# A change to a kernel

A Trainium2 kernel in Tile. Each change is traced through the code before it is run; then its result is given, and at the end why.

## The inputs

From the reference program:

~~~python
D_MODEL = 1024
BATCH = 1
SEQ = 1024
DEPTH = 1
GRID_W = 64
CTX_LEN = 256
MLSTM_HEADS = 8
MLSTM_DH = 128
MLSTM_W = MLSTM_HEADS * MLSTM_DH
MLSTM_CHUNK = 64
GLA_HEADS = 4
GLA_DK_HEAD = 128
GLA_DV_HEAD = 256
GLA_DK = GLA_HEADS * GLA_DK_HEAD
GLA_DV = GLA_HEADS * GLA_DV_HEAD
GLA_RANK = 16
GLA_TAU = 16.0
GLA_CHUNK = 16
D_FF = 2816
ALPHA = (2.0 * DEPTH) ** 0.25
BETA = (8.0 * DEPTH) ** -0.25
EPS = 1e-5
SPLITS = (MLSTM_W, MLSTM_W, MLSTM_W, MLSTM_W, 4 * MLSTM_HEADS, GLA_DK, GLA_DK, GLA_DV, GLA_DV, 2 * GLA_RANK, D_MODEL, D_MODEL)
N_IN = sum(SPLITS)
kernel_name = 'hybrid_mlstm_gla_convglu_prefix'
_first_inputs = setup_inputs
_narrow_inputs = setup_inputs
~~~

The reference program's inputs, by name, type and shape:

~~~text
x: float32 [1, 1024, 1024]
c: float32 [1, 1024]
ctx: float32 [1, 256, 1024]
c_ctx: float32 [1024]
w_mod: float32 [1, 1024, 6144]
b_mod: float32 [1, 6144]
w_in: float32 [1, 1024, 9280]
b_in: float32 [1, 9280]
conv_qk: float32 [1, 3, 2048]
gla_gate_w_fwd: float32 [1, 16, 512]
gla_gate_b_fwd: float32 [1, 512]
gla_gate_w_bwd: float32 [1, 16, 512]
gla_gate_b_bwd: float32 [1, 512]
mlstm_norm_g: float32 [1, 1024]
gla_norm_g: float32 [1, 1024]
w_branch_mlstm: float32 [1, 1024, 1024]
w_branch_gla: float32 [1, 1024, 1024]
w_out: float32 [1, 1024, 1024]
ln1_g: float32 [1, 1024]
ln1_b: float32 [1, 1024]
w_up: float32 [1, 1024, 5632]
b_up: float32 [1, 5632]
ffn_conv_w: float32 [1, 3, 3, 2816]
ffn_conv_b: float32 [1, 2816]
w_down: float32 [1, 2816, 1024]
b_down: float32 [1, 1024]
ln2_g: float32 [1, 1024]
ln2_b: float32 [1, 1024]
~~~

## The kernel

This version passes the check below. Parts that the changes do not touch are left out, as marked.

~~~python
from contextlib import ExitStack
import concourse.bass as bass
import concourse.tile as tile
from concourse import mybir
F32 = mybir.dt.float32
F32R = mybir.dt.float32r
I32 = mybir.dt.int32
U8 = mybir.dt.uint8
AF = mybir.ActivationFunctionType
ALU = mybir.AluOpType
PSUM = bass.MemoryType.PSUM
DRAM = bass.MemoryType.DRAM
P = 128
D = 1024
SEQ = 1024
CTX = 256
KD = D // P
D_FF = 2816
NF = D_FF // P
GRID_W = 64
ROWS = SEQ // GRID_W
MH = 8
GH = 4
O_QM, O_KM, O_VM, O_OM, O_GM = 0, 1024, 2048, 3072, 4096
O_QG, O_KG, O_VG, O_ZG, O_RG, O_GA, O_GB = 4128, 4640, 5152, 6176, 7200, 7232, 8256
ALPHA = 2.0 ** 0.25
EPS = 1e-5
QS = 128.0 ** -0.5
TAU = 16.0
NEG = -1e30
N_RES = 10
def layer_kernel(ctx, tc, I, out, dbg=None):
    nc = tc.nc
    V, A, G, T, SY = nc.vector, nc.scalar, nc.gpsimd, nc.tensor, nc.sync
    I = {n: (a[0] if n not in ("x", "c", "ctx", "c_ctx") else a) for n, a in I.items()}
    x, cx = I["x"][0], I["ctx"][0]
    w_in, b_in = I["w_in"], I["b_in"]
    cst = ctx.enter_context(tc.tile_pool(name="cst", bufs=1))
    stg = ctx.enter_context(tc.tile_pool(name="stg", bufs=1))
    ub = ctx.enter_context(tc.tile_pool(name="ub", bufs=1))
    sl = ctx.enter_context(tc.tile_pool(name="sl", bufs=1))
    ps = ctx.enter_context(tc.tile_pool(name="ps", bufs=2, space=PSUM))
    dr = ctx.enter_context(tc.tile_pool(name="dr", bufs=1, space=DRAM))
    cnt = [0]
    def nm(s):
        cnt[0] += 1
        return f"{s}_{cnt[0]}"
    def pt(tag, shape):
        return ps.tile(shape, F32, tag=tag, name=nm(tag))
    half = {}
    def slot(i, shape, dt=F32):
        if i in (8, 9, 10, 11):
            n = 1
            for w in shape[1:]:
                n *= w
            tag = "kk" if i < 10 else "qq"
            if i % 2 == 0:
                half[tag] = sl.tile([P, 2, n], dt, tag=tag, name=nm(tag))
            v = half[tag][0:shape[0], i % 2, :]
            return v if len(shape) == 2 else v.rearrange("p (a b) -> p a b", b=shape[2])
        return sl.tile(shape, dt, tag=f"s{i}", name=nm(f"s{i}"))
    def ubt(i, shape, dt=F32):
        return ub.tile(shape, dt, tag=f"u{i}", name=nm(f"u{i}"))
    def drt(name, shape, dt=F32):
        return dr.tile(shape, dt, tag=name, name=name)
    def tap(name, t):
        if dbg is not None and name in dbg:
            SY.dma_start(dbg[name], t)
    scn = ExitStack()
    sc = scn.enter_context(tc.tile_pool(name="scn", bufs=1))
    A.preload_act_table_set("natural_log_exp_and_others")
    ident = cst.tile([P, P], F32, name="ident")
    ones = cst.tile([P, 1], F32, name="ones")
    V.memset(ones[:], 1.0)
    zero = cst.tile([P, 1], F32, name="zero")
    V.memset(zero[:], 0.0)
    ti = slot(0, [P, P], I32)
    si = slot(1, [P, P], I32)
    xi = slot(2, [P, P], I32)
    df = slot(3, [P, P])
    xf = slot(4, [P, P])
    tf = slot(5, [P, P])
    G.iota(ti[:], pattern=[[1, P]], base=0, channel_multiplier=0)
    G.iota(si[:], pattern=[[0, P]], base=0, channel_multiplier=1)
    V.tensor_tensor(df[:], ti[:], si[:], op=ALU.subtract)
    V.tensor_scalar(ident[:], df[:], 0.0, None, op0=ALU.is_equal)
    pk0 = [(I["c"][0], 8), (I["c_ctx"], 8), (I["b_mod"][0:2048], 16)]
    pk = [(I["b_up"], 44), (I["ffn_conv_b"], 22)]
    pk2 = [(b_in[O_QM:O_QM + 1024], 8), (b_in[O_KM:O_KM + 1024], 8), (b_in[O_OM:O_OM + 1024], 8),
           (b_in[O_QG:O_QG + 512], 4), (b_in[O_KG:O_KG + 512], 4), (b_in[O_ZG:O_ZG + 1024], 8),
           (b_in[O_GA:O_GA + 1024], 8), (b_in[O_GB:O_GB + 1024], 8),
           (I["mlstm_norm_g"], 8), (I["gla_norm_g"], 8),
           (I["conv_qk"][0], 16), (I["conv_qk"][1], 16), (I["conv_qk"][2], 16),
           (I["gla_gate_b_fwd"], 4), (I["gla_gate_b_bwd"], 4)]
    def pack(items, name, pool):
        n = sum(w for _, w in items)
        rows = slot({"col0": 6, "colA": 6, "colB": 7, "colC": 6, "colD": 7}[name], [P, P])
        r = 0
        for ap, w in items:
            SY.dma_start(rows[r:r + w, :], ap.rearrange("(a b) -> a b", b=P))
            r += w
        p = pt("pt", [P, P])
        T.transpose(p[:, 0:n], rows[0:n, :], ident[0:n, 0:n])
        col = pool.tile([P, n], F32, name=name)
        V.tensor_copy(col[:], p[:, 0:n])
        return col
    col0 = pack(pk0, "col0", cst)
    sC = cst.tile([P, KD, 2], F32, name="sC")
    cc = col0[:, 0:16].rearrange("p (s k) -> p k s", s=2)
    sig = cst.tile([P, KD, 2], F32, name="sig")
    A.activation(sig[:], cc, AF.Exp, scale=-1.0)
# ... lines 112 to 122 left out
    XS = [10, 11, 12, 13, 14, 15, 4, 5]
# ... lines 124 to 140 left out
    mcol = cst.tile([P, 16, 2], F32, name="mcol")
    V.tensor_tensor(mcol[:], mp[:], col0[:, 16:32].unsqueeze(2).to_broadcast([P, 16, 2]), op=ALU.add)
    V.tensor_scalar(mcol[:, 8:16, :], mcol[:, 8:16, :], 1.0, None, op0=ALU.add)
    colB = pack(pk2, "colB", cst)
    colA = pack(pk, "colA", cst)
    cw = [I["ffn_conv_w"][a, b] for a in range(3) for b in range(3)]
    colC = pack([(a, 22) for a in cw[:5]], "colC", cst)
    colD = pack([(a, 22) for a in cw[5:]], "colD", cst)
    def convw(tap_, f):
        t = colC if tap_ < 5 else colD
        i = (tap_ if tap_ < 5 else tap_ - 5) * 22 + f
        return t[:, i:i + 1]
    bup = colA[:, 0:44]
    cb = colA[:, 44:66]
    c_qm, c_km, c_om, c_qg, c_kg, c_zg, c_ga, c_gb, c_nm, c_ng = 0, 8, 16, 24, 28, 32, 40, 48, 56, 64
    c_cv, c_gwf, c_gwb = 72, 120, 124
    def cB(i):
        return colB[:, i:i + 1]
# ... lines 159 to 161 left out
    ngb = cst.tile([P, 8], F32, name="ngb")
# ... lines 163 to 165 left out
    for j in range(3):
        o = c_cv + 16 * j
        V.tensor_scalar(colB[:, o:o + 8], colB[:, o:o + 8], 0.5 * QS, None, op0=ALU.mult)
        V.tensor_scalar(colB[:, o + 8:o + 16], colB[:, o + 8:o + 16], 0.5, None, op0=ALU.mult)
    V.tensor_tensor(xi[:], ti[:], si[:], op=ALU.bitwise_xor)
    V.tensor_copy(xf[:], xi[:])
    lmask = sc.tile([P, 7, P], U8, name="lmask")
    for l in range(7):
        h = 1 << l
        V.tensor_scalar(tf[:], xf[:], float(2 * h), None, op0=ALU.is_lt)
        V.scalar_tensor_tensor(lmask[:, l, :], xf[:], float(h), tf[:], op0=ALU.is_ge, op1=ALU.mult)
    diag2 = sc.tile([P, P], F32, name="diag2")
    V.tensor_scalar(diag2[:], df[:], 0.0, 2.0, op0=ALU.is_equal, op1=ALU.mult)
    rmask = sc.tile([P, 2, P], F32, name="rmask")
    V.tensor_scalar(rmask[:, 0, :], df[:], 0.0, NEG, op0=ALU.is_lt, op1=ALU.mult)
    V.tensor_scalar(rmask[:, 1, :], df[:], 0.0, NEG, op0=ALU.is_gt, op1=ALU.mult)
    def rsqrt(y, v, tmp):
        V.tensor_scalar(y.bitcast(I32), v.bitcast(I32), -0.5, float(0x5F3759DF), op0=ALU.mult, op1=ALU.add)
        for _ in range(3):
            V.scalar_tensor_tensor(tmp, y, -0.5, y, op0=ALU.mult, op1=ALU.mult)
            V.tensor_tensor(tmp, tmp, v, op=ALU.mult)
            V.scalar_tensor_tensor(y, tmp, 1.5, y, op0=ALU.add, op1=ALU.mult)
    def split(hi, lo, src, eng=G):
        A.activation(hi, src, AF.Copy)
        eng.tensor_tensor(lo, src, hi.bitcast(F32), op=ALU.subtract)
    def wload(segs, nk=KD, k0=0, eng=G, into=None):
        parts = []
        for k4 in range(0, nk, 2):
            n = min(2, nk - k4)
            raw = stg.tile([P, 2, 256], F32, tag="raw", name=nm("raw"), bufs=4)
            r0 = (k0 + k4) * P
            wid = 0
            for src, c0, w, dst in segs:
                SY.dma_start(raw[:, 0:n, dst:dst + w],
                             src[r0:r0 + n * P, c0:c0 + w].rearrange("(k p) c -> p k c", p=P))
                wid = max(wid, dst + w)
            if into is None:
                hi = stg.tile([P, 2, 256], F32R, tag="whi", name=nm("whi"), bufs=6)
                lo = stg.tile([P, 2, 256], F32R, tag="wlo", name=nm("wlo"), bufs=6)
            else:
                hi, lo = (t[k4 // 4][:, k4 % 4:k4 % 4 + 2, :] for t in into)
            split(hi[:, 0:n, 0:wid], lo[:, 0:n, 0:wid], raw[:, 0:n, 0:wid], eng)
            parts.append((hi, lo))
        def w(k, c, n):
            hi, lo = parts[k // 2]
            return hi[:, k % 2, c:c + n], lo[:, k % 2, c:c + n]
        return w
    def mm3(p, lhs, rhs, nk=KD):
        for k in range(nk):
            lh, ll = lhs(k)
            rh, rl = rhs(k)
            T.matmul(p, lh, rh, start=k == 0, stop=False)
            T.matmul(p, lh, rl, start=False, stop=False)
            T.matmul(p, ll, rh, start=False, stop=k == nk - 1)
# ... lines 220 to 223 left out
    utmp = [0]
    def make_u(srcs, k, hi, lo, s):
        n = len(srcs) * P
        p = pt("pa", [P, 512])
        for j, t in enumerate(srcs):
            T.transpose(p[:, j * P:(j + 1) * P], t[:, k * P:(k + 1) * P], ident[:])
        utmp[0] ^= 1
        u = slot(6 + utmp[0], [P, 512])
        A.activation(u[:, 0:n], p[:, 0:n], AF.Identity, scale=mcol[:, 8 + k, s:s + 1], bias=mcol[:, k, s:s + 1])
        V.tensor_copy(hi, u[:, 0:n])
        V.scalar_tensor_tensor(lo, hi.bitcast(F32), -1.0, u[:, 0:n], op0=ALU.mult, op1=ALU.add)
    for nb in range(2):
# ... lines 236 to 239 left out
    def u_blk(b):
        if b < 2:
            return lambda k: (uh[k][:, b * 512:b * 512 + 512], ul[k][:, b * 512:b * 512 + 512])
        return lambda k: (cuh[k // 4][:, k % 4, :], cul[k // 4][:, k % 4, :])
    def u_tok(t):
        if t < 8:
            return lambda k: (uh[k][:, t * P:(t + 1) * P], ul[k][:, t * P:(t + 1) * P])
        o = (t - 8) * P
        return lambda k: (cuh[k // 4][:, k % 4, o:o + P], cul[k // 4][:, k % 4, o:o + P])
    BW = [512, 512, 256]
    def proj(w, c, b):
        p = pt("pj", [P, 512])
        mm3(p[:, 0:BW[b]], lambda k: w(k, c, P), u_blk(b))
        return p
    raw = slot(14, [P, KD, P])
    G.memset(raw[:], 0.0)
    gb = sc.tile([P, 1], F32, name="gb")
    G.memset(gb[:], 0.0)
    for src, n, row in [(O_GM, 8, 64), (O_GM + 8, 8, 96), (O_GM + 16, 8, 0), (O_GM + 24, 8, 32),
                        (O_RG, 16, 16), (O_RG + 16, 16, 48)]:
# ... lines 260 to 264 left out
    L = SEQ + CTX
    gr = slot(6, [P, L])
    ir = slot(7, [64, L])
    for b in range(3):
        p = proj(lambda k, c, n: (ghi[:, k, :], glo[:, k, :]), 0, b)
        of = 0 if b == 2 else CTX + b * 512
# ... lines 271 to 274 left out
    gw = sc.tile([64, 512], F32, name="gw")
    G.memset(gw[:], 0.0)
    SY.dma_start(gw[16:32, :], I["gla_gate_w_fwd"])
    SY.dma_start(gw[48:64, :], I["gla_gate_w_bwd"])
    la_d = [[drt(f"la{d}{h}", [P, L]) for h in range(GH)] for d in range(2)]
    z = 0
    for h in range(GH):
        for d in range(2):
            for b in range(3):
# ... lines 284 to 286 left out
                T.matmul(p[:, 0:n], gw[32 * d:32 * d + 32, h * P:(h + 1) * P], gr[32 * d:32 * d + 32, o:o + n],
                         start=True, stop=True)
                bias = cB((c_gwf if d == 0 else c_gwb) + h)
                t = slot(12 + z, [P, 512])
                m = slot((14, 5)[z], [P, 512])
                z ^= 1
                V.tensor_scalar(m[:, 0:n], p[:, 0:n], bias, 0.0, op0=ALU.add, op1=ALU.min)
                V.scalar_tensor_tensor(t[:, 0:n], m[:, 0:n], 2.0, p[:, 0:n], op0=ALU.mult, op1=ALU.subtract)
                A.activation(t[:, 0:n], t[:, 0:n], AF.Exp, bias=ngb[:, 4 * d + h:4 * d + h + 1])
                A.activation(t[:, 0:n], t[:, 0:n], AF.Ln, bias=ones[:])
                G.tensor_tensor(m[:, 0:n], m[:, 0:n], t[:, 0:n], op=ALU.subtract)
                SY.dma_start(la_d[d][h][:, b * 512:b * 512 + n], m[:, 0:n])
    F = gr[0:64, :]
    lf = slot(8, [64, L])
    mm = slot(9, [64, L])
    bb = slot(15, [64, L])
    rs = slot(4, [64, L])
    A.activation(lf[:], F, AF.Abs)
    A.activation(lf[:], lf[:], AF.Exp, scale=-1.0)
    A.activation(lf[:], lf[:], AF.Ln, bias=ones[0:64, :])
    V.tensor_scalar(bb[:], F, 0.0, None, op0=ALU.min)
    V.tensor_tensor(lf[:], bb[:], lf[:], op=ALU.subtract)
    V.tensor_tensor_scan(mm[0:32, :], lf[0:32, :], ir[0:32, :], 0.0, ALU.add, ALU.max)
    V.tensor_tensor_scan(mm[32:64, ::-1], lf[32:64, ::-1], ir[32:64, ::-1], 0.0, ALU.add, ALU.max)
    G.memset(rs[:], 1.0)
    G.memset(rs[0:32, ::P], 0.0)
    G.memset(rs[32:64, P - 1::P], 0.0)
    V.tensor_tensor_scan(bb[0:32, :], rs[0:32, :], lf[0:32, :], 0.0, ALU.mult, ALU.add)
    V.tensor_tensor_scan(bb[32:64, ::-1], rs[32:64, ::-1], lf[32:64, ::-1], 0.0, ALU.mult, ALU.add)
    ra = ir
    V.tensor_tensor(ra[:], ir[:], bb[:], op=ALU.subtract)
    rr = bb
    V.tensor_tensor(rr[:], bb[:], mm[:], op=ALU.subtract)
    rr3 = rr[:].rearrange("p (j t) -> p j t", t=P)
    mm3_ = mm[:].rearrange("p (j t) -> p j t", t=P)
    ra3 = ra[:].rearrange("p (j t) -> p j t", t=P)
    wk = slot(6, [64, L])
    wk3 = wk[:].rearrange("p (j t) -> p j t", t=P)
    V.tensor_tensor(wk3[0:32], ra3[0:32], rr3[0:32, :, P - 1:P].to_broadcast([32, 10, P]), op=ALU.add)
    V.tensor_tensor(wk3[32:64], ra3[32:64], rr3[32:64, :, 0:1].to_broadcast([32, 10, P]), op=ALU.add)
    A.activation(wk[:], wk[:], AF.Exp)
    re = lf
    re3 = re[:].rearrange("p (j t) -> p j t", t=P)
    V.tensor_tensor(re3[0:32, 1:10], rr3[0:32, 1:10], mm3_[0:32, 0:9, P - 1:P].to_broadcast([32, 9, P]), op=ALU.add)
    V.tensor_tensor(re3[32:64, 0:9], rr3[32:64, 0:9], mm3_[32:64, 1:10, 0:1].to_broadcast([32, 9, P]), op=ALU.add)
    dec = sc.tile([64, 10], F32, name="dec")
    G.memset(dec[:], 0.0)
    A.activation(dec[0:32, 1:10], re3[0:32, 1:10, P - 1], AF.Exp)
    A.activation(dec[32:64, 0:9], re3[32:64, 0:9, 0], AF.Exp)
    A.activation(mm[:], mm[:], AF.Exp, scale=-1.0)
    rr_d = [drt(f"rr{d}", [MH, SEQ]) for d in range(2)]
    re_d = [drt(f"re{d}", [MH, SEQ]) for d in range(2)]
    dec_d = drt("dec_d", [2, MH * 10])
    for d in range(2):
        o = CTX if d == 0 else 0
        SY.dma_start(rr_d[d][:], rr[32 * d:32 * d + 8, o:o + SEQ])
        SY.dma_start(re_d[d][:], re[32 * d:32 * d + 8, o:o + SEQ])
        SY.dma_start(dec_d[d:d + 1, :].rearrange("o (h j) -> (o h) j", h=MH), dec[32 * d:32 * d + 8, :])
    decb = sc.tile([P, 2, MH, 10], F32, name="decb")
    SY.dma_start(decb[:].rearrange("p d h j -> p d (h j)"),
                 dec_d[:].unsqueeze(0).to_broadcast([P, 2, MH * 10]))
    tabs = []
    for name, src in (("ta", ra), ("twk", wk), ("tem", mm)):
        tb = sc.tile([P, 10, 2, 8], F32, name=name)
        for j0, n in ((0, 8), (8, 2)):
            p = pt("pt", [P, 8, 64])
            for j in range(n):
                T.transpose(p[:, j, :], src[:, (j0 + j) * P:(j0 + j + 1) * P], ident[0:64, 0:64])
            V.tensor_copy(tb[:, j0:j0 + n], p[:, 0:n].rearrange("p j (d r) -> p j d r", d=2)[:, :, :, 0:8])
        tabs.append(tb)
    ta, twk, tem = tabs
    def jx(d, c):
        return c if d else (c + 2 if c < 8 else c - 8)
    def vbias(off):
        t = sc.tile([P, 256], F32, tag="vb", name=nm("vb"), bufs=2)
        SY.dma_start(t[:], b_in[off:off + 256].unsqueeze(0).to_broadcast([P, 256]))
        return t
    hg_d = [drt(f"hg{j}", [P, SEQ]) for j in range(8)]
    hm_d = [drt(f"hm{j}", [P, SEQ]) for j in range(8)]
    tha_d = [drt(f"tha{j}", [P, SEQ]) for j in range(8)]
    thb_d = [drt(f"thb{j}", [P, SEQ]) for j in range(8)]
    def gate_block(dst, off, cb0, j2):
        w = wload([(w_in, off + j2 * 256, 256, 0)])
        for e in range(2):
            j = 2 * j2 + e
            for b in range(2):
                p = proj(w, e * P, b)
                t = sc.tile([P, 512], F32, tag="gt", name=nm("gt"), bufs=2)
                A.activation(t[:], p[:], AF.Tanh, scale=0.5, bias=cB(cb0 + j))
                SY.dma_start(dst[j][:, b * 512:b * 512 + 512], t[:])
    def gla_proj(h):
        w = wload([(w_in, O_QG + h * P, P, 0), (w_in, O_KG + h * P, P, P)])
        q = slot(0, [P, SEQ])
        k = slot(1, [P, L])
        for b in range(2):
            p = proj(w, 0, b)
            A.activation(q[:, b * 512:b * 512 + 512], p[:], AF.Identity, scale=QS, bias=cB(c_qg + h))
        for b in range(3):
            p = proj(w, P, b)
            A.activation(k[:, b * 512:b * 512 + BW[b]], p[:, 0:BW[b]], AF.Identity, bias=cB(c_kg + h))
        vb = vbias(O_VG + h * 256)
        w = wload([(w_in, O_VG + h * 256, 256, 0)])
        vs = [slot(2 + 2 * (h % 2) + i, [P, 5, 256]) for i in range(2)]
        for t0 in range(0, 10, 2):
            p = pt("pj", [P, 2, 256])
            for i in range(2):
                mm3(p[:, i, :], u_tok(t0 + i), lambda k: w(k, 0, 256))
            if t0 < 8:
                V.tensor_tensor(vs[t0 // 4][:, t0 % 4:t0 % 4 + 2, :], p[:],
                                vb[:].unsqueeze(1).to_broadcast([P, 2, 256]), op=ALU.add)
            else:
                for i in range(2):
                    V.tensor_tensor(vs[i][:, 4, :], p[:, i, :], vb[:], op=ALU.add)
        def v(c):
            return vs[c // 4][:, c % 4, :] if c < 8 else vs[c - 8][:, 4, :]
        return q, k, v
    def gla_scan(h, q, k, v):
        et = [slot(6 + d, [P, L]) for d in range(2)]
        qq = sl.tile([P, 2, SEQ], F32, tag="qq", name=nm("qq"))
        kk = sl.tile([P, 2, L], F32, tag="kk", name=nm("kk"))
# ... lines 407 to 426 left out
        def pairs(t, d0, hs, o, n):
            a = t[:, d0, o:o + 1]
            ln = t.shape[2]
            return bass.AP(tensor=a.tensor, offset=a.offset,
                           ap=[a.ap[0], [2 * hs, n], [(1 - 2 * d0) * ln + hs, 2], [1, hs]])
# ... lines 432 to 454 left out
        dec2 = sc.tile([P, 2, 8], F32, tag="gdec", name=nm("gdec"), bufs=2)
# ... lines 456 to 467 left out
        def sbc(c):
            return sbs[c // 4][:, c % 4, :]
        def sfc(c):
            return fst[:, c % 4, :]
# ... lines 472 to 476 left out
        def upd(d, c):
            t, st, cn = ((sf, sfc, c + 1), (sb, sbc, c - 1))[d]
            p = pt("pt", [P, 256])
            T.matmul(p[:], t[:, c * P:(c + 1) * P], v(c), start=True, stop=True)
            V.scalar_tensor_tensor(st(cn), st(c), dec2[:, d, c:c + 1], p[:], op0=ALU.mult, op1=ALU.add)
# ... lines 482 to 484 left out
        for g in range(2):
            po = [pt("po", [P, 2, 256]) for _ in range(2)]
            ss = sc.tile([P, 3, 4], F32, tag="gss", name=nm("gss"), bufs=2)
# ... lines 488 to 496 left out
            for i in range(4):
                sq = sc.tile([P, 256], F32, tag="hn", name=nm("sq"), bufs=3)
# ... lines 499 to 502 left out
            for i in range(4):
                hn = sc.tile([P, 256], F32, tag="hn", name=nm("hn"), bufs=3)
# ... lines 505 to 514 left out
        vb = vbias(O_VM + pr * 256)
# ... lines 516 to 552 left out
    def ml_scan(h, q, k, v):
        def kc(c):
            o = c * P if c < 8 else c * P + 1
            return k[:, o:o + P]
        dt_, et, kt, cs = [], [], [], []
        e2 = sl.tile([P, 2, SEQ], F32, tag="qq", name=nm("qq"))
        k2 = sl.tile([P, 2, 10, P], F32, tag="kk", name=nm("kk"))
# ... lines 560 to 608 left out
        st = sc.tile([P, 8, 2], F32, tag="mst", name=nm("mst"), bufs=2)
        sx = sc.tile([P, 8, 6], F32, tag="msx", name=nm("msx"), bufs=2)
        for c0, n in ((0, 3), (3, 3), (6, 2)):
            for d in range(2):
# ... lines 613 to 617 left out
                r = sc.tile([P, 3], F32, tag="rd", name=nm("rd"), bufs=4)
# ... lines 619 to 632 left out
        rs_ = sc.tile([P, 3, 8], F32, tag="mrs", name=nm("mrs"), bufs=2)
# ... lines 634 to 645 left out
    for h in range(GH):
        q, k, v = gla_proj(h)
        gla_scan(h, q, k, v)
# ... lines 649 to 661 left out
    def mod_rows(b):
        acc = ubt(19, [P, 512])
# ... lines 664 to 672 left out
        T.matmul(p[0:1, :], ones[:], acc[:], start=True, stop=True)
        V.tensor_copy(acc[0:1, :], p[0:1, :])
        SY.dma_start(md_d[b * 512:b * 512 + 512].unsqueeze(0), acc[0:1, :])
    def gated(off, cb0, src_d, base, silu):
        hi, lo = [], []
        for j2 in range(4):
            w = wload([(w_in, off + j2 * 256, 256, 0)])
            for e in range(2):
                j = 2 * j2 + e
                hi.append(slot(j, [P, SEQ], F32R))
                lo.append(slot(8 + j, [P, SEQ], F32R))
                hr = ubt(16, [P, SEQ])
                SY.dma_start(hr[:], src_d[j][:])
                th = ubt(17, [P, SEQ])
                ht = ubt(18, [P, SEQ])
                zt = ubt(19, [P, SEQ]) if silu else None
                for b in range(2):
                    s_ = slice(b * 512, b * 512 + 512)
                    p = proj(w, e * P, b)
                    A.activation(th[:, s_], p[:], AF.Tanh, scale=0.5, bias=cB(cb0 + j))
                    if silu:
                        A.activation(zt[:, s_], p[:], AF.Identity, scale=0.5, bias=cB(cb0 + j))
                        V.tensor_tensor(zt[:, s_], zt[:, s_], hr[:, s_], op=ALU.mult)
                        V.scalar_tensor_tensor(ht[:, s_], th[:, s_], 1.0, zt[:, s_], op0=ALU.add, op1=ALU.mult)
                    else:
                        V.scalar_tensor_tensor(ht[:, s_], th[:, s_], 1.0, hr[:, s_], op0=ALU.add, op1=ALU.mult)
                    split(hi[j][:, s_], lo[j][:, s_], ht[:, s_])
        return hi, lo
    ya_d = [drt(f"ya{j}", [P, SEQ]) for j in range(8)]
    ghi_, glo_ = gated(O_ZG, c_zg, hg_d, 0, True)
    gate_block(tha_d, O_GA, c_ga, 3)
    for j2 in range(4):
# ... lines 705 to 707 left out
        for e in range(2):
# ... lines 709 to 711 left out
            for b in range(2):
# ... lines 713 to 715 left out
                V.scalar_tensor_tensor(th[:, s_], th[:, s_], 1.0, p[:], op0=ALU.add, op1=ALU.mult)
                SY.dma_start(ya_d[j][:, s_], th[:, s_])
    mhi_, mlo_ = gated(O_OM, c_om, hm_d, 4, False)
    xhi, xlo = [], []
    for j2 in range(4):
        w = wload([(I["w_branch_mlstm"], j2 * 256, 256, 0)])
        for e in range(2):
# ... lines 723 to 729 left out
            for b in range(2):
# ... lines 731 to 735 left out
                split(xhi[j][:, s_], xlo[j][:, s_], th[:, s_])
    scn.close()
    lt = ExitStack()
    lp = lt.enter_context(tc.tile_pool(name="lp", bufs=1))
# ... lines 740 to 744 left out
    frow = lp.tile([8, 5, P], F32, tag="n", name="frow", bufs=2)
# ... lines 746 to 752 left out
    SY.dma_start(fr_d[:].rearrange("v (a b) -> a v b", a=8), frow[:, 0:4, :])
    def rowb(t, src):
        SY.dma_start(t, src.to_broadcast(list(t.shape)))
    g1b = ubt(16, [P, D])
# ... lines 757 to 763 left out
    bst = cst.tile([P, 8, 4, 6], F32, name="bst")
    mv = cst.tile([P, 8, 2], F32, name="mv")
    rv = cst.tile([P, 8, 3], F32, name="rv")
    def norm(y, n, t, gain, bias):
        V.bn_aggr(mv[:, t, :], bst[:, t, :, :])
        V.tensor_scalar(rv[:, t, 0:1], mv[:, t, 1:2], EPS, None, op0=ALU.add)
        rsqrt(rv[:, t, 1:2], rv[:, t, 0:1], rv[:, t, 2:3])
        V.scalar_tensor_tensor(y, n, mv[:, t, 0:1], gain, op0=ALU.subtract, op1=ALU.mult)
        V.scalar_tensor_tensor(y, y, rv[:, t, 1:2], bias, op0=ALU.mult, op1=ALU.add)
    wo = I["w_out"]
    wres = [([slot(4, [P, 4, 256], F32R), slot(5, [P, 4, 256], F32R)], [slot(12, [P, 4, 256], F32R), slot(13, [P, 4, 256], F32R)]),
            ([slot(6, [P, 4, 256], F32R), slot(7, [P, 4, 256], F32R)], [slot(14, [P, 4, 256], F32R), slot(15, [P, 4, 256], F32R)])]
    wb = {}
    def mixcol(t, cb_, y):
        s_ = slice(cb_ * 256, cb_ * 256 + 256)
        xs = lp.tile([P, 256], F32, tag="xs", name=nm("xs"), bufs=2)
        SY.dma_start(xs[:], x[t * P:(t + 1) * P, s_])
        p = pt("pj", [P, 256])
        mm3(p[:], lambda k: (xhi[k][:, t * P:(t + 1) * P], xlo[k][:, t * P:(t + 1) * P]), lambda k: wb[cb_](k, 0, 256))
        V.tensor_tensor(y, p[:], g1b[:, s_], op=ALU.mult)
        V.scalar_tensor_tensor(y, xs[:], ALPHA, y, op0=ALU.mult, op1=ALU.add)
        V.bn_stats(bst[:, t, cb_, :], y)
    uhi, ulo = [], []
    for th in range(2):
        for cb_ in ((0, 1, 2, 3), (3, 0, 1, 2))[th]:
            if th == 0 or cb_ == 2:
                wb[cb_] = wload([(wo, cb_ * 256, 256, 0)], into=wres[cb_] if cb_ < 2 else None)
            last = cb_ == 3 - th
            s_ = slice(cb_ * 256, cb_ * 256 + 256)
            if last:
                uhi.append([slot(4 * th + i, [P, 2, 512], F32R) for i in range(4)])
                ulo.append([slot(8 + 4 * th + i, [P, 2, 512], F32R) for i in range(4)])
            for t in range(4 * th, 4 * th + 4):
                if not last:
                    y = lp.tile([P, 256], F32, tag="y", name=nm("y"), bufs=3)
# ... lines 799 to 801 left out
                n = lp.tile([P, D], F32, tag="n", name=nm("n"), bufs=2)
                a = cb_ * 256
                SY.dma_start(n[:, 0:a], x1_d[t][:, 0:a])
                if a + 256 < D:
                    SY.dma_start(n[:, a + 256:D], x1_d[t][:, a + 256:D])
                mixcol(t, cb_, n[:, s_])
                u = lp.tile([P, D], F32, tag="u", name=nm("u"), bufs=1)
                norm(u[:], n[:], t, ugb[:], ubb[:])
# ... lines 810 to 823 left out
    fp = ft.enter_context(tc.tile_pool(name="fp", bufs=1))
    gl_d = [drt(f"gl{f}", [P, SEQ]) for f in range(N_RES, NF)]
    glu = {}
    for f in range(NF):
        w = wload([(I["w_up"], f * P, P, 0), (I["w_up"], D_FF + f * P, P, P)])
        g = fp.tile([P, ROWS, GRID_W], F32, tag="g", name=nm("g"), bufs=2)
        val = fp.tile([P, SEQ], F32, tag="val", name=nm("val"), bufs=1)
        gf = g[:].rearrange("p r c -> p (r c)")
        for b in range(2):
            for e, (dst, bi) in enumerate(((gf, f), (val[:], NF + f))):
                p = pt("pj", [P, 512])
                mm3(p[:], lambda k: w(k, e * P, P),
                    lambda k: (uhi[b][k // 2][:, k % 2, :], ulo[b][k // 2][:, k % 2, :]))
                A.activation(dst[:, b * 512:b * 512 + 512], p[:], AF.Identity, bias=bup[:, bi:bi + 1])
        acc = fp.tile([P, ROWS, GRID_W], F32, tag="acc", name=nm("acc"), bufs=1)
        A.activation(acc[:], g[:], AF.Identity, scale=convw(4, f), bias=cb[:, f:f + 1])
        for ky in range(3):
            for kx in range(3):
# ... lines 842 to 859 left out
    fin = ctx.enter_context(tc.tile_pool(name="fin", bufs=1))
    b1_d = [drt(f"b1{t}", [P, D]) for t in range(8)]
    def reload(f, i, j):
        t = fin.tile([P, SEQ], F32, tag="gl", name=nm("gl"), bufs=1)
        SY.dma_start(t[:], gl_d[f - N_RES][:])
        mk = slot if f < N_RES + 8 else ubt
        hi, lo = mk(i, [P, SEQ], F32R), mk(j, [P, SEQ], F32R)
        split(hi[:], lo[:], t[:])
        glu[f] = (hi, lo)
    def gcol(f0, t):
        return lambda k: (glu[f0 + k][0][:, t * P:(t + 1) * P], glu[f0 + k][1][:, t * P:(t + 1) * P])
    g2b = fin.tile([P, D], F32, name="g2b")
    rowb(g2b[:], md_d[3072:4096].unsqueeze(0))
    bank = [0]
    def dbank():
        bank[0] += 1
        return pt(("pj", "pa", "po", "pt")[bank[0] % 4], [P, 256])
    for cb_ in range(4):
        w = wload([(I["w_down"], cb_ * 256, 256, 0)], nk=N_RES, eng=V)
        s_ = slice(cb_ * 256, cb_ * 256 + 256)
        gab = fin.tile([P, 256], F32, tag="gab", name=nm("gab"), bufs=2)
        bab = fin.tile([P, 256], F32, tag="bab", name=nm("bab"), bufs=2)
        rowb(gab[:], fr_d[2:3, s_])
        rowb(bab[:], fr_d[3:4, s_])
        for t in range(8):
            y = fin.tile([P, 256], F32, tag="y", name=nm("y"), bufs=2)
# ... lines 886 to 888 left out
            z = fin.tile([P, 256], F32, tag="z", name=nm("z"), bufs=2)
# ... lines 890 to 904 left out
    for cb_ in range(4):
# ... lines 906 to 926 left out
_INS = ['x', 'c', 'ctx', 'c_ctx', 'w_mod', 'b_mod', 'w_in', 'b_in', 'conv_qk', 'gla_gate_w_fwd', 'gla_gate_b_fwd',
        'gla_gate_w_bwd', 'gla_gate_b_bwd', 'mlstm_norm_g', 'gla_norm_g', 'w_branch_mlstm', 'w_branch_gla', 'w_out',
        'ln1_g', 'ln1_b', 'w_up', 'b_up', 'ffn_conv_w', 'ffn_conv_b', 'w_down', 'b_down', 'ln2_g', 'ln2_b']
def kernel(**inputs):
# ... lines 931 to 935 left out
    for name in _INS:
        a = np.ascontiguousarray(inputs[name])
        arrays[f"in_{name}_dram"] = a
        aps[name] = nc.dram_tensor(f"in_{name}_dram", a.shape, mybir.dt.from_np(a.dtype), kind="ExternalInput").ap()
    out = nc.dram_tensor("out_0_dram", (1, SEQ, D), F32, kind="ExternalOutput").ap()
# ... lines 941 to 946 left out
~~~

## The check

Each version is built for the chip and then run in the instruction-level simulator with its race detector on. The run must end, and the outputs must be finite and agree with the reference within bounds. A version can fail by a data race, a semaphore race, a deadlock, NaN or inf, wrong values, a read of memory that it has not written, or a refusal by the build. The simulator fills memory that was never written with NaN and refuses most reads of bytes that still belong to an earlier tile. Tile gives a tile its slot at its first write; tiles of one tag take their slots in the order in which the code first writes them, while other ready work may be reordered; a deadlock over slots is found when the kernel is built.

## Change 1, to the kernel above

~~~diff
--- before.py
+++ after.py
@@ -38,7 +38,8 @@
     cst = ctx.enter_context(tc.tile_pool(name="cst", bufs=1))
     stg = ctx.enter_context(tc.tile_pool(name="stg", bufs=1))
     ub = ctx.enter_context(tc.tile_pool(name="ub", bufs=1))
-    sl = ctx.enter_context(tc.tile_pool(name="sl", bufs=1))
+    slx = ExitStack()
+    sl = slx.enter_context(tc.tile_pool(name="sl", bufs=1))
     ps = ctx.enter_context(tc.tile_pool(name="ps", bufs=2, space=PSUM))
     dr = ctx.enter_context(tc.tile_pool(name="dr", bufs=1, space=DRAM))
     cnt = [0]
@@ -48,8 +49,9 @@
     def pt(tag, shape):
         return ps.tile(shape, F32, tag=tag, name=nm(tag))
     half = {}
+    sl0 = sl
     def slot(i, shape, dt=F32):
-        if i in (8, 9, 10, 11):
+        if i in (8, 9, 10, 11) and sl is sl0:
             n = 1
             for w in shape[1:]:
                 n *= w
@@ -85,26 +87,29 @@
     V.tensor_tensor(df[:], ti[:], si[:], op=ALU.subtract)
     V.tensor_scalar(ident[:], df[:], 0.0, None, op0=ALU.is_equal)
     pk0 = [(I["c"][0], 8), (I["c_ctx"], 8), (I["b_mod"][0:2048], 16)]
-    pk = [(I["b_up"], 44), (I["ffn_conv_b"], 22)]
     pk2 = [(b_in[O_QM:O_QM + 1024], 8), (b_in[O_KM:O_KM + 1024], 8), (b_in[O_OM:O_OM + 1024], 8),
            (b_in[O_QG:O_QG + 512], 4), (b_in[O_KG:O_KG + 512], 4), (b_in[O_ZG:O_ZG + 1024], 8),
            (b_in[O_GA:O_GA + 1024], 8), (b_in[O_GB:O_GB + 1024], 8),
            (I["mlstm_norm_g"], 8), (I["gla_norm_g"], 8),
            (I["conv_qk"][0], 16), (I["conv_qk"][1], 16), (I["conv_qk"][2], 16),
            (I["gla_gate_b_fwd"], 4), (I["gla_gate_b_bwd"], 4)]
-    def pack(items, name, pool):
-        n = sum(w for _, w in items)
-        rows = slot({"col0": 6, "colA": 6, "colB": 7, "colC": 6, "colD": 7}[name], [P, P])
+    def pack(items, name):
+        rows = slot({"col0": 6, "colB": 7}[name], [P, P])
         r = 0
         for ap, w in items:
-            SY.dma_start(rows[r:r + w, :], ap.rearrange("(a b) -> a b", b=P))
+            (SY if name == "col0" else A).dma_start(rows[r:r + w, :], ap.rearrange("(a b) -> a b", b=P))
             r += w
+        return rows
+    def columns(rows, items, name, pool):
+        n = sum(w for _, w in items)
         p = pt("pt", [P, P])
         T.transpose(p[:, 0:n], rows[0:n, :], ident[0:n, 0:n])
         col = pool.tile([P, n], F32, name=name)
         V.tensor_copy(col[:], p[:, 0:n])
         return col
-    col0 = pack(pk0, "col0", cst)
+    row0 = pack(pk0, "col0")
+    rowB = pack(pk2, "colB")
+    col0 = columns(row0, pk0, "col0", cst)
     sC = cst.tile([P, KD, 2], F32, name="sC")
     cc = col0[:, 0:16].rearrange("p (s k) -> p k s", s=2)
     sig = cst.tile([P, KD, 2], F32, name="sig")
@@ -141,17 +146,7 @@
     mcol = cst.tile([P, 16, 2], F32, name="mcol")
     V.tensor_tensor(mcol[:], mp[:], col0[:, 16:32].unsqueeze(2).to_broadcast([P, 16, 2]), op=ALU.add)
     V.tensor_scalar(mcol[:, 8:16, :], mcol[:, 8:16, :], 1.0, None, op0=ALU.add)
-    colB = pack(pk2, "colB", cst)
-    colA = pack(pk, "colA", cst)
-    cw = [I["ffn_conv_w"][a, b] for a in range(3) for b in range(3)]
-    colC = pack([(a, 22) for a in cw[:5]], "colC", cst)
-    colD = pack([(a, 22) for a in cw[5:]], "colD", cst)
-    def convw(tap_, f):
-        t = colC if tap_ < 5 else colD
-        i = (tap_ if tap_ < 5 else tap_ - 5) * 22 + f
-        return t[:, i:i + 1]
-    bup = colA[:, 0:44]
-    cb = colA[:, 44:66]
+    colB = columns(rowB, pk2, "colB", cst)
     c_qm, c_km, c_om, c_qg, c_kg, c_zg, c_ga, c_gb, c_nm, c_ng = 0, 8, 16, 24, 28, 32, 40, 48, 56, 64
     c_cv, c_gwf, c_gwb = 72, 120, 124
     def cB(i):
@@ -224,14 +219,14 @@
     utmp = [0]
     def make_u(srcs, k, hi, lo, s):
         n = len(srcs) * P
-        p = pt("pa", [P, 512])
+        utmp[0] += 1
+        p = pt(("pa", "po")[utmp[0] % 2], [P, 512])
         for j, t in enumerate(srcs):
             T.transpose(p[:, j * P:(j + 1) * P], t[:, k * P:(k + 1) * P], ident[:])
-        utmp[0] ^= 1
-        u = slot(6 + utmp[0], [P, 512])
+        u = slot((6, 7, 1, 2)[utmp[0] % 4], [P, 512])
         A.activation(u[:, 0:n], p[:, 0:n], AF.Identity, scale=mcol[:, 8 + k, s:s + 1], bias=mcol[:, k, s:s + 1])
         V.tensor_copy(hi, u[:, 0:n])
-        V.scalar_tensor_tensor(lo, hi.bitcast(F32), -1.0, u[:, 0:n], op0=ALU.mult, op1=ALU.add)
+        (V, G)[utmp[0] % 2].tensor_tensor(lo, u[:, 0:n], hi.bitcast(F32), op=ALU.subtract)
     for nb in range(2):
         for k in range(KD):
             make_u(xt[4 * nb:4 * nb + 4], k, uh[k][:, nb * 512:nb * 512 + 512], ul[k][:, nb * 512:nb * 512 + 512], 0)
@@ -277,8 +272,8 @@
     SY.dma_start(gw[16:32, :], I["gla_gate_w_fwd"])
     SY.dma_start(gw[48:64, :], I["gla_gate_w_bwd"])
     la_d = [[drt(f"la{d}{h}", [P, L]) for h in range(GH)] for d in range(2)]
-    z = 0
-    for h in range(GH):
+    zz = [0]
+    def log_gates(h):
         for d in range(2):
             for b in range(3):
                 n = BW[b]
@@ -287,74 +282,77 @@
                 T.matmul(p[:, 0:n], gw[32 * d:32 * d + 32, h * P:(h + 1) * P], gr[32 * d:32 * d + 32, o:o + n],
                          start=True, stop=True)
                 bias = cB((c_gwf if d == 0 else c_gwb) + h)
+                zz[0] ^= 1
+                z = zz[0]
                 t = slot(12 + z, [P, 512])
                 m = slot((14, 5)[z], [P, 512])
-                z ^= 1
                 V.tensor_scalar(m[:, 0:n], p[:, 0:n], bias, 0.0, op0=ALU.add, op1=ALU.min)
                 V.scalar_tensor_tensor(t[:, 0:n], m[:, 0:n], 2.0, p[:, 0:n], op0=ALU.mult, op1=ALU.subtract)
                 A.activation(t[:, 0:n], t[:, 0:n], AF.Exp, bias=ngb[:, 4 * d + h:4 * d + h + 1])
                 A.activation(t[:, 0:n], t[:, 0:n], AF.Ln, bias=ones[:])
                 G.tensor_tensor(m[:, 0:n], m[:, 0:n], t[:, 0:n], op=ALU.subtract)
                 SY.dma_start(la_d[d][h][:, b * 512:b * 512 + n], m[:, 0:n])
-    F = gr[0:64, :]
-    lf = slot(8, [64, L])
-    mm = slot(9, [64, L])
-    bb = slot(15, [64, L])
-    rs = slot(4, [64, L])
-    A.activation(lf[:], F, AF.Abs)
-    A.activation(lf[:], lf[:], AF.Exp, scale=-1.0)
-    A.activation(lf[:], lf[:], AF.Ln, bias=ones[0:64, :])
-    V.tensor_scalar(bb[:], F, 0.0, None, op0=ALU.min)
-    V.tensor_tensor(lf[:], bb[:], lf[:], op=ALU.subtract)
-    V.tensor_tensor_scan(mm[0:32, :], lf[0:32, :], ir[0:32, :], 0.0, ALU.add, ALU.max)
-    V.tensor_tensor_scan(mm[32:64, ::-1], lf[32:64, ::-1], ir[32:64, ::-1], 0.0, ALU.add, ALU.max)
-    G.memset(rs[:], 1.0)
-    G.memset(rs[0:32, ::P], 0.0)
-    G.memset(rs[32:64, P - 1::P], 0.0)
-    V.tensor_tensor_scan(bb[0:32, :], rs[0:32, :], lf[0:32, :], 0.0, ALU.mult, ALU.add)
-    V.tensor_tensor_scan(bb[32:64, ::-1], rs[32:64, ::-1], lf[32:64, ::-1], 0.0, ALU.mult, ALU.add)
-    ra = ir
-    V.tensor_tensor(ra[:], ir[:], bb[:], op=ALU.subtract)
-    rr = bb
-    V.tensor_tensor(rr[:], bb[:], mm[:], op=ALU.subtract)
-    rr3 = rr[:].rearrange("p (j t) -> p j t", t=P)
-    mm3_ = mm[:].rearrange("p (j t) -> p j t", t=P)
-    ra3 = ra[:].rearrange("p (j t) -> p j t", t=P)
-    wk = slot(6, [64, L])
-    wk3 = wk[:].rearrange("p (j t) -> p j t", t=P)
-    V.tensor_tensor(wk3[0:32], ra3[0:32], rr3[0:32, :, P - 1:P].to_broadcast([32, 10, P]), op=ALU.add)
-    V.tensor_tensor(wk3[32:64], ra3[32:64], rr3[32:64, :, 0:1].to_broadcast([32, 10, P]), op=ALU.add)
-    A.activation(wk[:], wk[:], AF.Exp)
-    re = lf
-    re3 = re[:].rearrange("p (j t) -> p j t", t=P)
-    V.tensor_tensor(re3[0:32, 1:10], rr3[0:32, 1:10], mm3_[0:32, 0:9, P - 1:P].to_broadcast([32, 9, P]), op=ALU.add)
-    V.tensor_tensor(re3[32:64, 0:9], rr3[32:64, 0:9], mm3_[32:64, 1:10, 0:1].to_broadcast([32, 9, P]), op=ALU.add)
-    dec = sc.tile([64, 10], F32, name="dec")
-    G.memset(dec[:], 0.0)
-    A.activation(dec[0:32, 1:10], re3[0:32, 1:10, P - 1], AF.Exp)
-    A.activation(dec[32:64, 0:9], re3[32:64, 0:9, 0], AF.Exp)
-    A.activation(mm[:], mm[:], AF.Exp, scale=-1.0)
-    rr_d = [drt(f"rr{d}", [MH, SEQ]) for d in range(2)]
-    re_d = [drt(f"re{d}", [MH, SEQ]) for d in range(2)]
-    dec_d = drt("dec_d", [2, MH * 10])
-    for d in range(2):
-        o = CTX if d == 0 else 0
-        SY.dma_start(rr_d[d][:], rr[32 * d:32 * d + 8, o:o + SEQ])
-        SY.dma_start(re_d[d][:], re[32 * d:32 * d + 8, o:o + SEQ])
-        SY.dma_start(dec_d[d:d + 1, :].rearrange("o (h j) -> (o h) j", h=MH), dec[32 * d:32 * d + 8, :])
-    decb = sc.tile([P, 2, MH, 10], F32, name="decb")
-    SY.dma_start(decb[:].rearrange("p d h j -> p d (h j)"),
-                 dec_d[:].unsqueeze(0).to_broadcast([P, 2, MH * 10]))
-    tabs = []
-    for name, src in (("ta", ra), ("twk", wk), ("tem", mm)):
-        tb = sc.tile([P, 10, 2, 8], F32, name=name)
-        for j0, n in ((0, 8), (8, 2)):
-            p = pt("pt", [P, 8, 64])
-            for j in range(n):
-                T.transpose(p[:, j, :], src[:, (j0 + j) * P:(j0 + j + 1) * P], ident[0:64, 0:64])
-            V.tensor_copy(tb[:, j0:j0 + n], p[:, 0:n].rearrange("p j (d r) -> p j d r", d=2)[:, :, :, 0:8])
-        tabs.append(tb)
-    ta, twk, tem = tabs
+    log_gates(0)
+    def ml_gates():
+        F = gr[0:64, :]
+        lf = slot(8, [64, L])
+        mm = slot(9, [64, L])
+        bb = slot(15, [64, L])
+        rs = slot(4, [64, L])
+        A.activation(lf[:], F, AF.Abs)
+        A.activation(lf[:], lf[:], AF.Exp, scale=-1.0)
+        A.activation(lf[:], lf[:], AF.Ln, bias=ones[0:64, :])
+        V.tensor_scalar(bb[:], F, 0.0, None, op0=ALU.min)
+        V.tensor_tensor(lf[:], bb[:], lf[:], op=ALU.subtract)
+        V.tensor_tensor_scan(mm[0:32, :], lf[0:32, :], ir[0:32, :], 0.0, ALU.add, ALU.max)
+        V.tensor_tensor_scan(mm[32:64, ::-1], lf[32:64, ::-1], ir[32:64, ::-1], 0.0, ALU.add, ALU.max)
+        G.memset(rs[:], 1.0)
+        G.memset(rs[0:32, ::P], 0.0)
+        G.memset(rs[32:64, P - 1::P], 0.0)
+        V.tensor_tensor_scan(bb[0:32, :], rs[0:32, :], lf[0:32, :], 0.0, ALU.mult, ALU.add)
+        V.tensor_tensor_scan(bb[32:64, ::-1], rs[32:64, ::-1], lf[32:64, ::-1], 0.0, ALU.mult, ALU.add)
+        ra = ir
+        V.tensor_tensor(ra[:], ir[:], bb[:], op=ALU.subtract)
+        rr = bb
+        V.tensor_tensor(rr[:], bb[:], mm[:], op=ALU.subtract)
+        rr3 = rr[:].rearrange("p (j t) -> p j t", t=P)
+        mm3_ = mm[:].rearrange("p (j t) -> p j t", t=P)
+        ra3 = ra[:].rearrange("p (j t) -> p j t", t=P)
+        wk = slot(6, [64, L])
+        wk3 = wk[:].rearrange("p (j t) -> p j t", t=P)
+        V.tensor_tensor(wk3[0:32], ra3[0:32], rr3[0:32, :, P - 1:P].to_broadcast([32, 10, P]), op=ALU.add)
+        V.tensor_tensor(wk3[32:64], ra3[32:64], rr3[32:64, :, 0:1].to_broadcast([32, 10, P]), op=ALU.add)
+        A.activation(wk[:], wk[:], AF.Exp)
+        re = lf
+        re3 = re[:].rearrange("p (j t) -> p j t", t=P)
+        V.tensor_tensor(re3[0:32, 1:10], rr3[0:32, 1:10], mm3_[0:32, 0:9, P - 1:P].to_broadcast([32, 9, P]), op=ALU.add)
+        V.tensor_tensor(re3[32:64, 0:9], rr3[32:64, 0:9], mm3_[32:64, 1:10, 0:1].to_broadcast([32, 9, P]), op=ALU.add)
+        dec = sc.tile([64, 10], F32, name="dec")
+        G.memset(dec[:], 0.0)
+        A.activation(dec[0:32, 1:10], re3[0:32, 1:10, P - 1], AF.Exp)
+        A.activation(dec[32:64, 0:9], re3[32:64, 0:9, 0], AF.Exp)
+        A.activation(mm[:], mm[:], AF.Exp, scale=-1.0)
+        rr_d = [drt(f"rr{d}", [MH, SEQ]) for d in range(2)]
+        re_d = [drt(f"re{d}", [MH, SEQ]) for d in range(2)]
+        dec_d = drt("dec_d", [2, MH * 10])
+        for d in range(2):
+            o = CTX if d == 0 else 0
+            SY.dma_start(rr_d[d][:], rr[32 * d:32 * d + 8, o:o + SEQ])
+            SY.dma_start(re_d[d][:], re[32 * d:32 * d + 8, o:o + SEQ])
+            SY.dma_start(dec_d[d:d + 1, :].rearrange("o (h j) -> (o h) j", h=MH), dec[32 * d:32 * d + 8, :])
+        decb = sc.tile([P, 2, MH, 10], F32, name="decb")
+        SY.dma_start(decb[:].rearrange("p d h j -> p d (h j)"),
+                     dec_d[:].unsqueeze(0).to_broadcast([P, 2, MH * 10]))
+        tabs = []
+        for name, src in (("ta", ra), ("twk", wk), ("tem", mm)):
+            tb = sc.tile([P, 10, 2, 8], F32, name=name)
+            for j0, n in ((0, 8), (8, 2)):
+                p = pt("pt", [P, 8, 64])
+                for j in range(n):
+                    T.transpose(p[:, j, :], src[:, (j0 + j) * P:(j0 + j + 1) * P], ident[0:64, 0:64])
+                V.tensor_copy(tb[:, j0:j0 + n], p[:, 0:n].rearrange("p j (d r) -> p j d r", d=2)[:, :, :, 0:8])
+            tabs.append(tb)
+        return rr_d, re_d, decb, tabs
     def jx(d, c):
         return c if d else (c + 2 if c < 8 else c - 8)
     def vbias(off):
@@ -645,6 +643,10 @@
         SY.dma_start(hm_d[h][:], hr[:])
     for h in range(GH):
         q, k, v = gla_proj(h)
+        if h == 0:
+            for i in range(1, GH):
+                log_gates(i)
+            rr_d, re_d, decb, (ta, twk, tem) = ml_gates()
         gla_scan(h, q, k, v)
         if h % 2 == 0:
             gate_block(thb_d, O_GB, c_gb, h // 2)
@@ -673,7 +675,7 @@
         T.matmul(p[0:1, :], ones[:], acc[:], start=True, stop=True)
         V.tensor_copy(acc[0:1, :], p[0:1, :])
         SY.dma_start(md_d[b * 512:b * 512 + 512].unsqueeze(0), acc[0:1, :])
-    def gated(off, cb0, src_d, base, silu):
+    def gated(off, cb0, src_d, silu):
         hi, lo = [], []
         for j2 in range(4):
             w = wload([(w_in, off + j2 * 256, 256, 0)])
@@ -699,7 +701,7 @@
                     split(hi[j][:, s_], lo[j][:, s_], ht[:, s_])
         return hi, lo
     ya_d = [drt(f"ya{j}", [P, SEQ]) for j in range(8)]
-    ghi_, glo_ = gated(O_ZG, c_zg, hg_d, 0, True)
+    ghi_, glo_ = gated(O_ZG, c_zg, hg_d, True)
     gate_block(tha_d, O_GA, c_ga, 3)
     for j2 in range(4):
         w = wload([(I["w_branch_gla"], j2 * 256, 256, 0)])
@@ -715,7 +717,23 @@
                 mm3(p[:], lambda k: w(k, e * P, P), lambda k: (ghi_[k][:, s_], glo_[k][:, s_]))
                 V.scalar_tensor_tensor(th[:, s_], th[:, s_], 1.0, p[:], op0=ALU.add, op1=ALU.mult)
                 SY.dma_start(ya_d[j][:, s_], th[:, s_])
-    mhi_, mlo_ = gated(O_OM, c_om, hm_d, 4, False)
+    rowF = ubt(19, [P, 3, P])
+    cw = [I["ffn_conv_w"][a, b] for a in range(3) for b in range(3)]
+    pkF = [[(I["b_up"], 44), (I["ffn_conv_b"], 22)], [(a, 22) for a in cw[:5]], [(a, 22) for a in cw[5:]]]
+    colF = []
+    for i, items in enumerate(pkF):
+        r = 0
+        for ap, w in items:
+            SY.dma_start(rowF[r:r + w, i, :], ap.rearrange("(a b) -> a b", b=P))
+            r += w
+        colF.append(columns(rowF[:, i, :], items, f"colF{i}", cst))
+    def convw(tap_, f):
+        t = colF[1] if tap_ < 5 else colF[2]
+        i = (tap_ if tap_ < 5 else tap_ - 5) * 22 + f
+        return t[:, i:i + 1]
+    bup = colF[0][:, 0:44]
+    cb = colF[0][:, 44:66]
+    mhi_, mlo_ = gated(O_OM, c_om, hm_d, False)
     xhi, xlo = [], []
     for j2 in range(4):
         w = wload([(I["w_branch_mlstm"], j2 * 256, 256, 0)])
@@ -735,6 +753,8 @@
                 V.tensor_tensor(th[:, s_], th[:, s_], ya[:, s_], op=ALU.add)
                 split(xhi[j][:, s_], xlo[j][:, s_], th[:, s_])
     scn.close()
+    slx.close()
+    sl = ctx.enter_context(tc.tile_pool(name="sl2", bufs=1))
     lt = ExitStack()
     lp = lt.enter_context(tc.tile_pool(name="lp", bufs=1))
     mrows = ubt(19, [8, 7, P])
@@ -776,7 +796,7 @@
     wb = {}
     def mixcol(t, cb_, y):
         s_ = slice(cb_ * 256, cb_ * 256 + 256)
-        xs = lp.tile([P, 256], F32, tag="xs", name=nm("xs"), bufs=2)
+        xs = lp.tile([P, 256], F32, tag="xs", name=nm("xs"), bufs=3)
         SY.dma_start(xs[:], x[t * P:(t + 1) * P, s_])
         p = pt("pj", [P, 256])
         mm3(p[:], lambda k: (xhi[k][:, t * P:(t + 1) * P], xlo[k][:, t * P:(t + 1) * P]), lambda k: wb[cb_](k, 0, 256))
@@ -787,7 +807,7 @@
     for th in range(2):
         for cb_ in ((0, 1, 2, 3), (3, 0, 1, 2))[th]:
             if th == 0 or cb_ == 2:
-                wb[cb_] = wload([(wo, cb_ * 256, 256, 0)], into=wres[cb_] if cb_ < 2 else None)
+                wb[cb_] = wload([(wo, cb_ * 256, 256, 0)], into=wres[cb_] if cb_ < 2 else None, eng=V if th == 0 else G)
             last = cb_ == 3 - th
             s_ = slice(cb_ * 256, cb_ * 256 + 256)
             if last:
@@ -805,7 +825,7 @@
                 if a + 256 < D:
                     SY.dma_start(n[:, a + 256:D], x1_d[t][:, a + 256:D])
                 mixcol(t, cb_, n[:, s_])
-                u = lp.tile([P, D], F32, tag="u", name=nm("u"), bufs=1)
+                u = lp.tile([P, D], F32, tag="u", name=nm("u"), bufs=2)
                 norm(u[:], n[:], t, ugb[:], ubb[:])
                 G.tensor_scalar(n[:], n[:], mv[:, t, 0:1], rv[:, t, 1:2], op0=ALU.subtract, op1=ALU.mult)
                 SY.dma_start(n_d[t][:], n[:])
@@ -827,7 +847,7 @@
     for f in range(NF):
         w = wload([(I["w_up"], f * P, P, 0), (I["w_up"], D_FF + f * P, P, P)])
         g = fp.tile([P, ROWS, GRID_W], F32, tag="g", name=nm("g"), bufs=2)
-        val = fp.tile([P, SEQ], F32, tag="val", name=nm("val"), bufs=1)
+        val = fp.tile([P, SEQ], F32, tag="val", name=nm("val"), bufs=2)
         gf = g[:].rearrange("p r c -> p (r c)")
         for b in range(2):
             for e, (dst, bi) in enumerate(((gf, f), (val[:], NF + f))):
@@ -835,7 +855,7 @@
                 mm3(p[:], lambda k: w(k, e * P, P),
                     lambda k: (uhi[b][k // 2][:, k % 2, :], ulo[b][k // 2][:, k % 2, :]))
                 A.activation(dst[:, b * 512:b * 512 + 512], p[:], AF.Identity, bias=bup[:, bi:bi + 1])
-        acc = fp.tile([P, ROWS, GRID_W], F32, tag="acc", name=nm("acc"), bufs=1)
+        acc = fp.tile([P, ROWS, GRID_W], F32, tag="acc", name=nm("acc"), bufs=2)
         A.activation(acc[:], g[:], AF.Identity, scale=convw(4, f), bias=cb[:, f:f + 1])
         for ky in range(3):
             for kx in range(3):
@@ -860,7 +880,7 @@
     fin = ctx.enter_context(tc.tile_pool(name="fin", bufs=1))
     b1_d = [drt(f"b1{t}", [P, D]) for t in range(8)]
     def reload(f, i, j):
-        t = fin.tile([P, SEQ], F32, tag="gl", name=nm("gl"), bufs=1)
+        t = fin.tile([P, SEQ], F32, tag="gl", name=nm("gl"), bufs=2)
         SY.dma_start(t[:], gl_d[f - N_RES][:])
         mk = slot if f < N_RES + 8 else ubt
         hi, lo = mk(i, [P, SEQ], F32R), mk(j, [P, SEQ], F32R)
~~~

### Trace

1. The diff in order.
   - `sl` moves to its own `slx` stack, and `slot` takes the half-tile path only while `sl is sl0`.
   - `pack` splits into a row load (tags s6, s7; `colB` rows on the ACT queue) and `columns`. The rows of `colB` load before `col0` is transposed.
   - `colA`, `colC` and `colD` leave the front. They return later as `colF`, from `rowF` in tag u19.
   - `make_u` rotates PSUM tags pa/po and slots `(6, 7, 1, 2)`. Its `lo` is computed on V or G.
   - `log_gates(h)` and `ml_gates()` become functions. Head 0 runs early, the rest after `gla_proj(0)`.
   - `gated` loses the argument `base`.
   - `slx.close()`, then pool `sl2`.
   - `bufs` grow for xs, u, val, acc and gl. One `wload` takes `eng=V`.

2. Pool closing. SBUF pools open as cst, stg, ub, sl, scn. `scn.close()` comes before `slx.close()`, so the SBUF order is last in, first out; ps and dr are in other memories. `slot` and the `sl.tile` uses read `sl` through the closure, so `uhi`, `wres` and `glu` take tiles from `sl2`. Is a tile of the old pool read after the close? `mhi_` and `mlo_` are consumed by the branch loop before it. `xhi` must survive, and its allocating line is left out. The sixteen slots taken by `wres`, `uhi` and `ulo` during `mixcol` imply that it lives in ub. Nothing printed reads an old slot afterwards.

3. Space. After the close, the printed tiles of `sl2` are 4 KiB each: [P,1024], [P,4,256] and [P,2,512], sixteen tags, 64 KiB. The old pool held kk of 2*1280*4 = 10 KiB, qq of 8 KiB, and about 5 KiB (1280 fp32 or slightly more) in s1 to s7 and s15. That is about 10 KiB more. Growth is 8 KiB in fp, 4 KiB in fin and 5 KiB in lp, never all at once. The growth fits inside what was freed.

4. `rowF`. Rows 0:66, 0:110 and 0:88 of its three planes are written, and `columns` transposes only `rows[0:n, :]` with the same n. Tag u19 was last `acc` in `mod_rows`; the following `gated` has `silu` False and takes none. `bup`, `cb` and `convw` are defined before the FFN loop reads them. This closes.

5. `log_gates` and `ml_gates`. `gla_proj(0)` takes slots 0, 1, 2 and 3. `gr` (6) and `ir` (7) stay live until `ml_gates`, and nothing in `gla_proj(0)` takes 6 or 7. `log_gates` uses 12, 13, 14 and 5; `ml_gates` uses 8, 9, 15, 4 and 6. All precede `gla_scan`'s `et`, `qq` and `kk` in code order. `wk = slot(6, …)` waits for readers of `gr`, among them the gate matmuls and `lf`, which come earlier. `rr_d`, `ta` and the others are bound at h == 0, before the mLSTM loop. No wait points forward.

6. `make_u` operands. `G.tensor_tensor(lo, u, hi.bitcast(F32))` reads only SBUF; the PSUM tile is read by the activation alone. So the rule in the Trainium skill's PSUM page that GpSimd cannot touch PSUM is kept. `lo = u - hi` is the former value. Tags pa and po have two buffers each, and each is evacuated by its own activation.

7. `make_u` slots. `utmp` starts at 0 and is raised first: call 1 takes index 1, slot 7; call 2 slot 1; call 3 slot 2; call 4 slot 6. Slots 1 and 2 were `si` and `xi`. Slot 1: `si` is last read by `V.tensor_tensor(xi[:], ti[:], si[:], op=ALU.bitwise_xor)`, whose output slot 2 has no earlier holder. It can run at once, so call 2 proceeds.

8. Slot 2: call 3 cannot write `u` until `xi` is released. Its readers begin with `V.tensor_copy(xf[:], xi[:])`. That is the first write of `xf`, tag s4. Is tag s4 free then? `XS = [10, 11, 12, 13, 14, 15, 4, 5]` lists eight slots, as many as the token tiles in `xt[4 * nb:4 * nb + 4]`, nb = 0 and 1. The line filling `xt` is left out. It must lie before `make_u`, and `XS` stands ahead of `mcol`, hence ahead of the `xf` write. Eight x tiles and two context tiles cannot fit without s4 and s5: 0 to 3 hold `ti`, `si`, `xi` and `df`, and 6 and 7 are the row and u slots.

9. With `xt[6]` in s4 first written before `xf`, code order in the tag gives s4 to `xt[6]` first, although `xf = slot(4, …)` is called earlier. `xf` then waits for `xt[6]` to be released. Its last reader is the transpose in `make_u` for nb = 1, k = 7, call 16.

10. Closing the loop. Call 3 needs s2, held by `xi`; `xi` waits on the copy into `xf`; `xf` waits for s4, held by `xt[6]` until call 16. Call 11, in nb = 1 (11 % 4 = 3), also needs s2 after call 3, and call 16's PSUM tile follows earlier ones of its tag. So call 16 cannot finish before call 3. In the old code `u` used only 6 and 7, so `xf` could wait until all `make_u` calls were over; the mask is needed only later. In tag s5, `tf` follows `xt[7]`, and the `lmask` operations read `xf` and `tf`.

11. Could reordering break it? `xf` cannot pass `xt[6]` in s4, and `u` cannot pass `xi` in s2. The cycle is over slots, independent of engine timing.

12. Remaining: `rowB` in s7 is read by `columns(rowB…)` before call 1 takes s7, and `row0` in s6 before call 4. Both waits point backward. The extra `bufs` only loosen waits.

13. Weighing. No race, unwritten read or wrong value was found. The slot cycle s2 to s4 to s2 is met at build on every schedule, given that the x tiles fill `XS` where that list is defined. The forecast is a deadlock over slots; the doubt is the unprinted load of `xt`.

Verdict before the run: it deadlocks (chance of passing: 30 in 100).

### Result

The version deadlocked.

~~~text
DeadlockException: Deadlock detected!
Tile s14_110_492 (needed by I-493, InstMemset from kernel.py::250) is waiting for a slot of tag 's14' of pool 'sl' (bufs=1); all of that tag's slots are held by s14_35_166.
Tile s4_5_85 (needed by I-251, InstTensorCopy from kernel.py::166) is waiting for a slot of tag 's4' of pool 'sl' (bufs=1); all of that tag's slots are held by s4_37_170.
Tile s2_67_315 (needed by I-316, InstActivation from kernel.py::227) is waiting for a slot of tag 's2' of pool 'sl' (bufs=1); all of that tag's slots are held by s2_3_83.
Tile po_78_364 (needed by I-365, InstMatmult from kernel.py::225) is waiting for a slot of tag 'po' of pool 'ps' (bufs=2); all of that tag's slots are held by po_66_310, po_74_346.
Tile vb_480_2901 (needed by I-2902, InstDMACopy from kernel.py::360) is waiting for a slot of tag 'vb' of pool 'scn' (bufs=2); all of that tag's slots are held by vb_154_865, vb_359_2084.
Tile whi_162_881 (needed by I-883, InstActivation from kernel.py::184) is waiting for a slot of tag 'whi' of pool 'stg' (bufs=6); all of that tag's slots are held by whi_136_708, whi_139_715, whi_142_722, whi_145_729, whi_156_869, whi_159_875.
Tile raw_326_1800 (needed by I-1801, InstDMACopy from kernel.py::194) is waiting for a slot of tag 'raw' of pool 'stg' (bufs=4); all of that tag's slots are held by raw_161_879, raw_164_885, raw_320_1788, raw_323_1794.
If the tiles on a line above must be live at the same time, raise bufs= for their tag or give some of them another tag.
  line 961, in kernel: with tile.TileContext(nc) as tc:
~~~

## Trying a fix

Step 10 found it. `s2_67_315`, the third `u`, waits for `xi` (`s2_3_83`); `xf` (`s4_5_85`) waits for x tile `s4_37_170`, which later `make_u` calls must read. `u` needs tags whose holders need no x tile: `ti` and `si` (s0, s1) end at the xor.

~~~diff
--- before.py
+++ after.py
@@ -224,5 +224,5 @@
         for j, t in enumerate(srcs):
             T.transpose(p[:, j * P:(j + 1) * P], t[:, k * P:(k + 1) * P], ident[:])
-        u = slot((6, 7, 1, 2)[utmp[0] % 4], [P, 512])
+        u = slot((6, 7, 0, 1)[utmp[0] % 4], [P, 512])
         A.activation(u[:, 0:n], p[:, 0:n], AF.Identity, scale=mcol[:, 8 + k, s:s + 1], bias=mcol[:, k, s:s + 1])
         V.tensor_copy(hi, u[:, 0:n])
~~~

The xor reads `ti` and `si` and writes `xi` in s2 as its first holder, so s0 and s1 free up without any x tile; `xf` may wait as before. Four rotating slots remain and no space is added. The risk is a context tile in s0 on a left-out line, unlikely since `XS` skips 8 and 9, or a later fault in the new `sl2` pool or deferred gates that the deadlock hid. Chance of passing: 86 in 100.

The patched version passed the check.

The pass confirms that a rotation without s2 ends the deadlock and that s0 was usable. It does not confirm what the left-out lines load: the try's "x tile `s4_37_170`" and its reading of the context tiles rest on them. The patch cures the fault for the check, keeps four rotating slots, and gives up only s2 as one of them. Another tag for `xf` and `tf` is a second place, untested. The patched version was not run on a chip.

## Why change 1 failed

The rule, as "The check" states it for Tile: a tile gets its slot at its first write, and tiles of one tag are first written in code order; pool `sl` has `bufs=1`. A slot for `u` must therefore come free without any later `make_u` call that queues behind it. In the passing kernel `u` used only slots 6 and 7, so `xi` and `xf` could wait until the x tiles were free.

On a chip. The build stops while the instructions are being ordered, so no program exists and nothing reaches a chip.

The trace in hindsight. The forecast was right. Steps 8 to 10 decided it, and the build stopped at the two slots, s2 and s4, that they name. Step 7 holds: `si` is written by `G.iota`, read for `df` and last read by the `bitwise_xor`, so call 2 proceeds; the patched version rests on the same for `ti`. Step 10 is false in "So call 16 cannot finish before call 3": call 16 takes `pa` and slot 6, and the even calls before it take only `pa`, s1 and s6, so no slot ties it to call 3. The cycle closes through the odd calls 9, 11, 13 and 15, which also read `xt[6]` and queue on `po` behind call 3. Step 5 leaves out a reader of `gr`: `V.tensor_scalar(bb[:], F, 0.0, None, op0=ALU.min)` reads it through `F`. That reader too comes before the first write of `wk`, so its conclusion stands.

That the s4 holder is an x tile rested on the unprinted load; the message settles only that another s4 tile stood before `xf`. The `po` line shows an odd call waiting behind calls 3 and 7, not the order of call 16's tag that step 10 used. The patched version passed, so the deadlock hid no second fault that the check finds.

To carry over. When a rotating temporary is given extra slots of a one-buffer tag, find the tile that last held each slot and check that its remaining readers can run without a slot that is freed only by later turns of the same rotation.
